# A change to a kernel

A Trainium2 kernel in raw Bass. Each change is traced through the code before it is run; then its result is given, and at the end why.

## The inputs

From the reference program:

~~~python
D_MODEL = 1024
BATCH = 1
SEQ = 512
DEPTH = 2
HEAD_DIM = 64
N_A_LAYERS = DEPTH // 2
N_B_LAYERS = DEPTH - N_A_LAYERS
MEM_LEN = 256
MEM_HEADS = 4
MEM_W = MEM_HEADS * HEAD_DIM
CONV_W = D_MODEL - MEM_W
CONV_K = 31
NSA_HEADS = (D_MODEL - MEM_W) // HEAD_DIM
NSA_W = NSA_HEADS * HEAD_DIM
NSA_KV_GROUPS = 2
HEADS_PER_GROUP = NSA_HEADS // NSA_KV_GROUPS
CMP_L = 32
CMP_STRIDE = 16
CMP_HID = 256
SEL_L = 64
N_SEL = 16
WIN = 512
Q_BLOCK = 128
D_FF = 4 * D_MODEL
KV_W = 6 * NSA_KV_GROUPS * HEAD_DIM
A_IN_W = 2 * CONV_W + MEM_W
B_IN_W = NSA_W + MEM_W + 3 * NSA_HEADS
DEPTH_2 = 1
RWKV_HEADS = 8
RWKV_WIDTH = RWKV_HEADS * HEAD_DIM
ATT_Q_HEADS = 8
ATT_KV_HEADS = 2
ATT_GROUP = ATT_Q_HEADS // ATT_KV_HEADS
ATT_WIDTH = ATT_Q_HEADS * HEAD_DIM
KV_WIDTH = ATT_KV_HEADS * HEAD_DIM
WINDOW = 128
BLOCK = 128
DECAY_LORA = 32
ICLR_LORA = 32
GATE_LORA = 96
D_FF_2 = 2816
N_BRANCH = 2
RMS_EPS = 1e-6
GN_EPS = 64e-5
ATT_COLS = ATT_WIDTH + 2 * KV_WIDTH
DEPTH_3 = 1
CHUNK = 64
def setup_inputs(seed=0):
    out = dict(first_inputs(seed))
    for name, value in second_inputs(seed + 1).items():
        if name != "x":
            out[name + "_2"] = value
    for name, value in third_inputs(seed + 2).items():
        if name != "x":
            out[name + "_3"] = value
    return out
def setup_inputs(seed=0):
    import zlib
    import numpy as np
    out = dict(_drawn_inputs(seed))
    spreads = {}
    factors = {'b_gate_b': 8.0, 'cmp_pe_k': 3.62, 'b_ada_3': 4.495, 'ssm_d_3': 5.839, 'b_glu_3': 6.192}
    for name, (base, spread) in spreads.items():
        noise = np.random.default_rng([zlib.crc32(name.encode()), seed]).standard_normal(out[name].shape)
        drawn = base * np.exp(spread * noise) if base else spread * noise
        out[name] = __import__('jax').numpy.asarray(drawn.astype(out[name].dtype))
    for name, factor in factors.items():
        out[name] = (out[name] * factor).astype(out[name].dtype)
    return out
~~~

## The kernel

This version passes the check below. Parts that the changes do not touch are left out, as marked.

~~~python
from contextlib import ExitStack
from typing import Callable, NamedTuple
import numpy as np
import concourse.bass as bass
from concourse import mybir
F = mybir.dt.float32
R = mybir.dt.float32r
I32 = mybir.dt.int32
ALU = mybir.AluOpType
ACT = mybir.ActivationFunctionType
AX = mybir.AxisListType
MUL, ADD, SUB, MAX, MIN = ALU.mult, ALU.add, ALU.subtract, ALU.max, ALU.min
class Clock:
    draft = True
    def __init__(self, sem, by=1):
        self.sem, self.by, self.n, self.of = sem, by, 0, {}
        self.named = set()
    def up(self, *name):
        self.n += self.by
        if name:
            self.mark(*name)
        return self.sem, self.by
    def mark(self, *name):
        assert name not in self.named, name
        self.named.add(name)
        self.of[name] = self.n
    def at(self, *name):
        return self.sem, (self.of.get(name, 0) if Clock.draft else self.of[name])
    def now(self):
        return self.sem, self.n
    def restart(self):
        self.n, self.named = 0, set()
class Ring:
    def __init__(self, tiles, former=None, at=0):
        self.former, self.at = former, at
        self.tiles, self.keys, self.n, self.given, self.slot = tiles, [], 0, {}, {}
    def take(self, *key):
        i, m = self.n, len(self.tiles)
        self.n += 1
        if Clock.draft:
            self.keys.append(key)
            self.slot[key] = self.tiles[i % m]
        assert self.keys[i] == key
        free = (None, 0) if i < m else self.given.get(self.keys[i - m], (None, 0))
        if i < m and self.former:
            free = self.former.last_of(self.at + i)
        assert Clock.draft or i < m or free[1], self.keys[i - m]
# ... lines 48 to 53 stand in the diff
    def of(self, *key):
        return self.slot.get(key, self.tiles[0]) if Clock.draft else self.slot[key]
    def give(self, clock, *key):
        up = clock.up(*key)
        self.given[key] = clock.now()
        return up
    def also(self, clock, *key):
        self.given[key] = clock.now()
# ... lines 62 to 64 left out
    def then_inc(self, sem, by):
        return self
# ... lines 67 to 70 left out
    def wait_ge(self, sem, v):
        if v > self.met.get(id(sem), 0):
            self.met[id(sem)] = v
            if self.eng is not None:
                self.eng.wait_ge(sem, v)
# ... lines 76 to 78 left out
    def mm(self, out, lhsT, rhs, start, stop):
        if self.eng is None:
            return IDLE
        return self.eng.matmul(out, lhsT, rhs, start=start, stop=stop, skip_group_check=True)
# ... lines 83 to 88 left out
    def f(self, out, src, func, bias=None, scale=1.0, accum=None):
        if self.eng is None:
            return IDLE
        kw = {} if accum is None else {"accum_out": accum}
        if bias is not None:
            kw["bias"] = bias
        return self.eng.activation(out, src, func, scale=scale, **kw)
class Vec(Seq):
    def tt(self, out, a, b, op):
        return IDLE if self.eng is None else self.eng.tensor_tensor(out, a, b, op)
# ... lines 99 to 106 left out
    def red(self, out, src, op, negate=False):
        if self.eng is None:
            return IDLE
        return self.eng.tensor_reduce(out, src, AX.X, op, negate=True) if negate else \
# ... lines 111 to 129 left out
def run(gen):
    for _ in gen:
        pass
class Next(NamedTuple):
    name: str
    gain: Callable
# ... lines 136 to 142 stand in the diff
        sem = lambda name: ctx.enter_context(nc.semaphore(name))
        self.P, self.C, self.D, self.G = Clock(sem("pe")), Clock(sem("act")), Clock(sem("dve")), Clock(sem("pool"))
        banks = [ctx.enter_context(nc.psum_tensor(f"bank{i}", [128, 512], F)) for i in range(8)]
        self.ps, self.po = Ring(banks[0:6]), Ring(banks[6:8])
# ... lines 147 to 150 left out
        self.raw = [sb(f"raw{i}", [128, 2048]) for i in range(self.NRAW)]
        self.lent_base = -(-nc.sbuf_base // 32) * 32
        self.whi = [sb(f"whi{i}", [128, 2048], R) for i in range(self.NSPL)]
        self.wlo = [sb(f"wlo{i}", [128, 2048], R) for i in range(self.NSPL)]
# ... lines 155 to 163 left out
        self.scr = Ring([sb(f"scr{i}", [128, 512]) for i in range(3)])
        self.sq = Ring([sb(f"sq{i}", [128, 512]) for i in range(2)])
        self.mods, self.mc, self.macc = sb("mods", [128, 48]), sb("mc", [128, 8]), sb("macc", [128, 512])
        self.act_base = -(-nc.sbuf_base // 32) * 32
        self.ah, self.al = sb("ah", [128, 8, 512], R), sb("al", [128, 8, 512], R)
        self.stage_base = -(-nc.sbuf_base // 32) * 32
        self.raw_in = [Clock(sem(f"raw_in{i}"), 16) for i in range(self.NRAW)]
        self.x_in = [Clock(sem(f"x_in{k}"), 16) for k in range(8)]
        self.small_in = {n: Clock(sem(f"in_{n}"), 16) for n in ("cst", "masks", "mem", "w2k", "w2v", "ssm")}
        self.gate_out = [Clock(sem(f"gate_out{i}"), 16) for i in range(2)]
        self.gate_in = [Clock(sem(f"gate_in{i}"), 16) for i in range(2)]
        self.u_in = [Clock(sem(f"u_in{i}"), 16) for i in range(2)]
        self.tab_out = {n: Clock(sem(f"tab_{n}"), 16) for n in ("zero", "XT", "TM", "WC")}
        self.stored = Clock(sem("stored"), 16)
        self.clocks = [self.P, self.C, self.D, self.G, *self.raw_in, *self.x_in, *self.small_in.values(),
                       *self.gate_out, *self.gate_in, *self.u_in, *self.tab_out.values(), self.stored]
# ... lines 180 to 186 stand in the diff
        return (ctx or self.ctx).enter_context(self.nc.sbuf_tensor(f"{name}_{self.n}", shape, dt))
    def tiles_at(self, base, end, shapes, rounded=()):
        out, o = {}, 0
        for n, shape in shapes.items():
            self.n += 1
            out[n] = self.nc.alloc_sbuf_tensor_at(f"{n}_{self.n}", [128, *shape], R if n in rounded else F,
                                                  offset=base + o)
            o += -(-4 * int(np.prod(shape)) // 32) * 32
        assert base + o <= end, base + o - end
        return out
# ... lines 197 to 203 left out
    def p(self, name, j=0, n=1):
        o, _ = PAR[name]
        return self.par[:, o + j:o + j + n]
# ... lines 207 to 213 stand in the diff
        if Clock.draft:
            self.loads.append((kind, src, kt, nw, after, gain))
        return i, self.raw[i % self.NRAW][:, 0:kt * nw].rearrange("p (k n) -> p k n", k=kt)
    def slab(self, W, r0, kt, c0, nw, after=None, gain=None):
        src = W[r0:r0 + kt * 128, c0:c0 + nw].rearrange("(k p) n -> p k n", p=128)
# ... lines 219 to 228 stand in the diff
            if other is not own and (banks or own is not self.P):
# ... lines 230 to 232 left out
    def sync(self, s):
        for i, (kind, src, kt, nw, after, gain) in enumerate(self.loads):
            slot = i % self.NRAW
# ... lines 236 to 243 left out
            s.dma(dst, src).then_inc(*self.raw_in[slot].up(i))
        for k in range(8):
            s.wait_ge(*self.C.at("y", k))
# ... lines 247 to 266 stand in the diff
                    g.tt(w, w, gain(k).unsqueeze(2).to_broadcast([128, 4, nw]), MUL).then_inc(*G.up())
                g.wait_ge(*G.now())
            for c in range(0, m, 1024):
                s = slice(c, min(c + 1024, m))
                g.ts(hi[:, s], raw[:, s], 1.0, MUL, 0.0, ADD).then_inc(*G.up())
            g.wait_ge(*G.now())
# ... lines 273 to 278 left out
    def lin(self, e, name, W, r0, kt, cols, act, ready=None, staggered=True, after=None,
            between=None, gain=None, start=0, behind=None, ahead=None, held=None, unread=0):
        P = self.P
        per = 2048 // (kt * 128) if kt in (1, 2, 4, 8) else 2
        n = start
        while n < len(cols):
# ... lines 285 to 287 left out
            hi, lo, split = self.slab(W, r0, kt, cols[n], 128 * m, (lambda n=n: held(n)) if held else after, gain)
# ... lines 289 to 316 left out
    def lin_opening(self, e, parts, act, high, low, order=range(8), unread=0):
        P, rows, slabs = self.P, [], []
        for name, n0, W, cols in parts:
            hi, lo, split = self.slab(W, 0, 8, cols[0], 128 * len(cols))
# ... lines 321 to 326 left out
        for k in order:
            ah, al = act(k)
            e.wait_ge(*high(k))
            for name, n, bank, hi, lo, s, split in rows:
                e.wait_ge(*split)
                e.mm(bank[:, :], hi[:, k, s], ah, k == order[0], False)
                e.mm(bank[:, :], lo[:, k, s], ah, False, False)
            e.wait_ge(*low(k))
            for name, n, bank, hi, lo, s, split in rows:
                t = e.mm(bank[:, :], hi[:, k, s], al, False, k == order[-1])
# ... lines 337 to 343 stand in the diff
        banks = []
        for t in range(nt):
# ... lines 346 to 349 left out
        for k0 in range(0, kt, step):
            hi, lo, split = self.slab(W, r0 + 128 * k0, step, c0, nw, after, gain)
# ... lines 352 to 356 left out
            for k, t in order:
                ah, al = act(k0 + k, t)
# ... lines 359 to 374 left out
        bank, free = self.ps.take(name, "sum")
# ... lines 376 to 380 left out
    def squares_pe(self, e, name, kt, n, unread=0):
        bank, free = self.ps.take(name, "sum")
# ... lines 383 to 398 left out
    def root_act(self, a, name, n, d, eps, after, ring=None):
# ... lines 400 to 423 left out
    def running_sum_pe(self, e, name, after, ring=None):
        bank, free = (ring or self.ps).take(name, "sum")
# ... lines 426 to 428 left out
    def roots_pe(self, e, name, after, by_token, ring=None):
# ... lines 430 to 485 left out
    def scaled_dve(self, d, name, x, gain, kt, n, hi, lo, free, bias=None, amid=None):
        D = self.D
# ... lines 488 to 507 left out
    def high_act(self, a, name, kt, n, hi, free, bias=None, amid=None):
# ... lines 509 to 518 left out
    def headnorm_roots_act(self, a, name, src, nt, ready, ss, sq, scale=1.0 / 64, eps=None):
        C = self.C
# ... lines 521 to 538 left out
        D = self.D
# ... lines 540 to 560 left out
        return dict(p=[self.sb("p", [128, 512], F, sc) for _ in range(self.NP)],
                    pt=[self.sb("pt", [128, 512], F, sc) for _ in range(self.NT - 2)] + self.sq.tiles,
                    st=self.sb("st", [128, self.NSM, 4, 2], F, sc))
    def small_of(self, T, i, n=1):
        t = T["st"][:, i // 2 % self.NSM, :, :]
        return [t[:, c, i % 2:i % 2 + n] for c in range(4)]
    def stream(self, e, bank, n, cols=None):
        for _ in range(n):
# ... lines 569 to 571 left out
        bank, free = self.nsa_b.take(name, "cs", qi)
# ... lines 573 to 580 left out
        bank, free = self.nsa_t.take(name, "cs turned", qi)
# ... lines 582 to 595 left out
        D, nm = self.D, self.cmp_s[:, 0, :]
        bank = self.nsa_b.of(name, "cs", qi)[:, 0:384].rearrange("p (h n) -> p h n", h=12)
        d.wait_ge(*self.P.at(name, "cs", qi))
        d.red(nm, bank, MAX, negate=True).then_inc(*D.up())
# ... lines 600 to 603 left out
        D = self.D
# ... lines 605 to 619 left out
    def attention_pe(self, e, name, units, T, ready, streams={}, blocks=0, lag=0, rings=None):
        P, (sr, tr) = self.P, rings or (self.ps, self.ps)
# ... lines 622 to 679 left out
        for free in (*sr.last(4), *tr.last(2)) if rings else ():
            e.wait_ge(*free)
    def attention_act(self, a, name, units, T, out, blocks=0, lag=0, rings=None):
        C, (sr, tr) = self.C, rings or (self.ps, self.ps)
# ... lines 684 to 713 left out
    def attention_dve(self, d, name, units, T, out=None, between=None, blocks=0, lag=0, rings=None):
        D, (sr, tr) = self.D, rings or (self.ps, self.ps)
# ... lines 716 to 798 left out
                        h1=[sb("h1", [128, 2, 64], F, s2) for _ in range(2)],
# ... lines 800 to 821 left out
            return dict(hh=self.sb("hh", [128, 2, 4, 512], R, sc), hl=self.sb("hl", [128, 2, 4, 512], R, sc),
                        gt=[self.sb("gt", [128, 512], F, sc) for _ in range(4)])
# ... lines 824 to 856 left out
        P, C, D = self.P, self.C, self.D
        banks = []
# ... lines 859 to 872 left out
        bank, free = self.ps.take("cv", j)
# ... lines 874 to 902 left out
        D, last = self.D, [None, None]
        banks = [self.po.of("taps", i) for i in range(2)]
# ... lines 905 to 937 left out
        bank, free = self.po.take("xin", "opening")
# ... lines 939 to 943 left out
    def conformer_pe(self, e):
        P, C, D = self.P, self.C, self.D
        W, A = self.A["a_w_in"][0], self.A
# ... lines 947 to 998 left out
        P, C, D = self.P, self.C, self.D
# ... lines 1000 to 1101 left out
        P, C, D = self.P, self.C, self.D
# ... lines 1103 to 1200 left out
    def residual_dve(self, d, name, scale, nxt=None, squares=True):
# ... lines 1202 to 1211 left out
        i, self.ada_n = self.ada_n, self.ada_n + 1
# ... lines 1213 to 1219 left out
        bank, free = self.ps.take("ada", n)
# ... lines 1221 to 1225 left out
    def ada_dve(self, d):
        D = self.D
        i, self.ada_d = self.ada_d, self.ada_d + 1
# ... lines 1229 to 1231 left out
        if part < 2:
# ... lines 1233 to 1237 left out
            for k in range(4):
# ... lines 1239 to 1244 left out
                t.then_inc(*(D.up() if k < 3 else D.up("ada part", n, part)))
            self.raw_free[r] = D.now()
            return
# ... lines 1248 to 1257 stand in the diff
                             for kind, W in (("gate", gate), ("value", up))])
                    continue
                for kind, W in (("gate", gate), ("value", up)):
                    if W is not None:
                        later = (lambda: [normed(3 if opening else 7)]) if g or (gate and p0) else None
                        cols = [W[1] + 128 * c for c in groups[g][p0:p0 + 2]]
                        self.lin(e, (name, kind, g, p0), W[0], 0, 8, cols, self.xact, normed,
                                 between=None if g or p0 or (gate and kind == "value") else between, after=later,
                                 unread=5 if g == p0 == 0 and name in ("mlp0", "mlp1", "ffn2") and W is (gate or up) else 0)
        def second(g):
            u, end = g % 2, last and g == len(groups) - 1
            self.lin(e, (name, "down", g), down, 512 * g, len(groups[g]), [128 * n for n in range(8)],
                     lambda k: (T["hh"][:, u, k, :], T["hl"][:, u, k, :]),
                     lambda k: self.D.at(name, "h", g, k), False,
                     behind=(lambda n: self.sums_behind_pe(e, last, n)) if end else None)
        for g in range(len(groups) + 1):
            if g < len(groups):
                first(g)
                if g == len(groups) - 1:
                    self.P.mark("used", name)
                if ada:
                    self.ada_pe(e)
            if g:
                second(g - 1)
                if ada and g < len(groups):
                    self.ada_pe(e)
    def relu_act(self, a, name, T, g, p0):
        for i in range(p0, p0 + 2):
            gt = T["gt"][i][:, :]
# ... lines 1287 to 1292 left out
    def relu_dve(self, d, name, T, g, p0):
        for i in range(p0, p0 + 2):
# ... lines 1295 to 1298 left out
            d.stt(T["gt"][i][:, :], self.ps.of(*key)[:, :], 0.0, self.rb[:, :], MAX, MUL).then_inc(
                *self.ps.give(self.D, *key))
            self.D.mark(name, "relu", g, i)
        for i in range(p0, p0 + 2):
# ... lines 1303 to 1309 stand in the diff
            if rooted:
                a.wait_ge(*D.at(name, "rooted", g, i))
                a.f(gt, gt, ACT.Silu).then_inc(*C.up(name, "silu", g, i))
            else:
                a.wait_ge(*P.at(*key))
                if g:
# ... lines 1316 to 1328 stand in the diff
                key = ((name, "gate", g, p0), i - p0)
                d.wait_ge(*P.at(*key))
                if g:
                    d.wait_ge(*D.at(name, "made", g - 1, i))
                d.tt(T["gt"][i][:, :], self.ps.of(*key)[:, :], self.rb[:, :], MUL).then_inc(*self.ps.give(D, *key))
                D.mark(name, "rooted", g, i)
        for i in pair:
            s, free = self.scr.take(name, "h", g, i)
            key = ((name, "value", g, p0), i - p0)
            d.wait_ge(*free)
            d.wait_ge(*P.at(*key))
            d.wait_ge(*C.at(name, "silu", g, i))
            d.tt(s[:, :], T["gt"][i][:, :], self.ps.of(*key)[:, :], MUL).then_inc(*self.ps.give(D, *key))
            if rooted:
# ... lines 1343 to 1357 stand in the diff
                else:
                    self.relu_act(a, name, T, g, p0)
        if squares:
            self.sums_act_in_psum(a, name, len(groups) - 1, nxt)
    def sums_act_in_psum(self, a, name, g, nxt):
        C = self.C
# ... lines 1364 to 1378 left out
    def sums_dve_in_psum(self, d, name, g, n, nxt):
        C, D = self.C, self.D
        def low(k):
# ... lines 1382 to 1386 left out
        def square(k):
# ... lines 1388 to 1390 left out
            if k > 1:
                d.wait_ge(*D.at(name, "xsq", k - 1))
            d.tt(self.rb[:, :], self.rb[:, :], self.sq.of(name, "xsq", k)[:, :], ADD).then_inc(
# ... lines 1394 to 1398 left out
                    square(k)
# ... lines 1400 to 1410 stand in the diff
                    else:
                        self.relu_dve(d, name, T, g, p0)
                    if turns:
                        turns(g)
                if ada:
                    self.ada_dve(d)
            if g:
                end = g == len(groups)
                if end:
                    D.mark(name, "rb free")
                for n in range(8):
                    key = ((name, "down", g - 1), n)
                    d.wait_ge(*P.at(*key))
                    d.wait_ge(*D.at(name, "sum", g - 2, n) if g > 1 else (None, 0))
                    bank = self.ps.of(*key)
                    if end and squares:
                        add(d, n, bank, bank[:, :]).then_inc(*D.up(name, "x", n))
                        self.sums_dve_in_psum(d, name, g - 1, n, nxt)
# ... lines 1429 to 1436 stand in the diff
                    self.ada_dve(d)
# ... lines 1438 to 1442 left out
    def relu_mlp_act(self, a, l, nxt, last=None):
# ... lines 1444 to 1449 left out
    def relu_mlp_dve(self, d, l, nxt, amid=None):
        name = f"mlp{l}"
        self.roots_dve(d, f"n{name}", False)
        add = lambda d, n, bank, out: d.tt(out, self.x[:, n, :], bank[:, :], ADD)
        self.mlp_dve(d, name, False, 32, self.mlp1_t[l], add, True, True, True, nxt, amid=amid)
# ... lines 1455 to 1470 left out
        P, T, banks = self.P, self.cmp_t, []
# ... lines 1472 to 1487 left out
        P, C, T = self.P, self.C, self.cmp_t
        bank, free = self.ps.take(name, "cmp")
# ... lines 1490 to 1502 left out
        P, D = self.P, self.D
        bank, free = self.ps.take("cmpk", "keys")
# ... lines 1505 to 1520 left out
        C, kb = self.C, self.cmp_t["kb"]
# ... lines 1522 to 1532 left out
        P, C, D = self.P, self.C, self.D
# ... lines 1534 to 1539 left out
        P, C = self.P, self.C
        a.wait_ge(*P.at("cmpk", "keys"))
        src = self.ps.of("cmpk", "keys")[:, 0:64].rearrange("p (g n) -> p g n", g=2)[:, :, 0:31]
# ... lines 1543 to 1553 left out
        T = self.cmp_t
# ... lines 1555 to 1561 left out
        C, D, T = self.C, self.D, self.cmp_t
        bank, ss = self.ps.of("cmpk", "cmp"), self.sm[0:31, 0:2]
# ... lines 1564 to 1591 left out
        return dict(nt=4, ss=self.bss[i], sq=self.sq.tiles), lambda t: self.bq[:, t, 512 * i:512 * i + 512]
# ... lines 1593 to 1600 left out
    def nsa_pe(self, e):
        P, C, D, A = self.P, self.C, self.D, self.A
        W = A["b_w_in"][0]
# ... lines 1604 to 1834 left out
    def some(gen, n):
        for _ in range(n):
            if next(gen, 0) == 0:
                return
# ... lines 1839 to 1851 left out
    def mixer2_pe(self, e):
        P, C, D, A, m = self.P, self.C, self.D, self.A, self.m2
        W, normed = A["w_in_2"][0], lambda k: D.at("nmix2", k)
        self.lin(e, "shift", W, 0, 8, [128 * n for n in range(12)] + [1472, 1600], self.xact, normed,
                 between=self.roots_once(e, "nmix2", "ffn1", True))
# ... lines 1857 to 1874 left out
        self.attention_pe(e, "swa", self.swa_units(), self.swa_at, [C.at("swk", "turned", 1)], {0: 6, 2: 8})
# ... lines 1876 to 1882 stand in the diff
            bank, free = self.po.take("mrg2", "unread")
# ... lines 1884 to 2137 left out
    def layout3(self):
# ... lines 2139 to 2161 left out
        rest = self.tiles_at(R + 6 * 8192, R + 6 * 8192 + 4 * NSSM + 3200, dict(H0=[4, 65], H1=[4, 65], Y1=[8, 2, 32]))
        self.H, self.Y1 = [rest["H0"], rest["H1"]], rest["Y1"]
# ... lines 2164 to 2170 stand in the diff
        at = lambda o, n, m: self.macc[:, o:o + n * m].rearrange("p (a b) -> p a b", b=m)
        shared = dict(st=self.macc[:, 400:432], z=at(432, 4, 4), t=at(448, 4, 4))
# ... lines 2173 to 2234 left out
    def opening_pe(self, e, T, parts):
        self.factors_pe(e, T)
        self.lin_opening(e, parts, self.xact, lambda k: self.C.at(T["name"], "hi", k), lambda k: self.D.at(T["name"], k),
                         unread=7 if T is self.ln1 else 0)
# ... lines 2239 to 2396 left out
    def ln1_act(self, a):
# ... lines 2398 to 2400 left out
        for k in range(9):
            if k < 8:
                a.wait_ge(*self.D.at("nffn3", "first", k))
                a.f(self.x[:, k, :], self.scr.of("nffn3", k)[:, :], ACT.Identity, scale=g[:, k:k + 1],
# ... lines 2405 to 2416 stand in the diff
            self.last_dve(d)
            d.tt(s[:, :], s[:, :], nmr, ADD).then_inc(*D.up(name, "first", k))
        first(0)
        for k in range(8):
# ... lines 2421 to 2431 left out
            R = self.factor_dve(d, T, 3)
# ... lines 2433 to 2468 left out
    def mixer3_pe(self, e):
# ... lines 2470 to 2484 left out
        bank, free = self.st_a.take("st", "unread", 1)
# ... lines 2486 to 2492 stand in the diff
            self.lin(e, "glu", A["w_glu_3"][0], 0, 4, [128 * n for n in range(4)],
                     lambda k: (self.ah[:, 4 + k, :], self.al[:, 4 + k, :]), lambda k: D.at("glu", "lo", k), after=second)
# ... lines 2495 to 3096 left out
            d.tt(gr, gr, w, ADD).then_inc(*D.up("ssm", j, "turn"))
# ... lines 3098 to 3115 stand in the diff
        self.relu_mlp_pe(e, 0, "out0")
# ... lines 3117 to 3783 left out
PAR, NPAR = _place(list(_PARW.items()))
_SSMW = dict(a_re=16, a_im=16, log_dt=16, b_re=256, b_im=256, c_re=256, c_im=256)
SSM, NSSM = _place(list(_SSMW.items()))
# ... lines 3787 to 3848 left out
~~~

## The check

Each version is built for the chip and then run in the instruction-level simulator with its race detector on. The run must end, and the outputs must be finite and agree with the reference within bounds. A version can fail by a data race, a semaphore race, a deadlock, NaN or inf, wrong values, a read of memory that it has not written, or a refusal by the build. The simulator fills memory that was never written with NaN and refuses most reads of bytes that still belong to an earlier tile.

## Change 1, to the kernel above

~~~diff
--- before.py
+++ after.py
@@ -48,6 +48,9 @@
         return self.slot[key], free
     def last(self, m):
         return [self.given.get(key, (None, 0)) for key in self.keys[self.n - m:self.n]]
+    def room(self, *key):
+        i, m = (0 if Clock.draft else self.keys.index(key)), len(self.tiles)
+        return self.given.get(self.keys[i - m], (None, 0)) if i >= m else (None, 0)
     def last_of(self, tile):
         i = self.n - 1 - (self.n - 1 - tile) % len(self.tiles)
         return self.given.get(self.keys[i], (None, 0))
@@ -136,7 +139,7 @@
     used: str
     late: bool
 class Net:
-    NRAW, NSPL = 3, 3
+    NRAW, NSPL, PIECES = 3, 3, 12
     def __init__(self, nc, ctx, A, out):
         self.nc, self.ctx, self.A, self.out = nc, ctx, A, out
         self.n = 0
@@ -180,7 +183,8 @@
         self.rings = [self.ps, self.po, self.nsa_s, self.nsa_t, self.nsa_b, self.st_s, self.st_a, self.st_o, self.st_m, self.scr, self.sq]
         c, self.rt = self.c, self.sm[:, 56:60]
         self.ident, self.ones = c("ident"), c("ones")
-        self.loads, self.raw_free, self.split_free, self.ada_at, self.u_before, self.query_load = [], {}, {}, {}, {}, {}
+        self.loads, self.raw_free, self.piece_free, self.ada_at, self.u_before, self.query_load = [], {}, {}, {}, {}, {}
+        self.split_at, self.pair_at, self.pair_first = {}, {}, {}
         self.layout()
     def sb(self, name, shape, dt=F, ctx=None):
         self.n += 1
@@ -207,7 +211,7 @@
     def restart(self):
         for x in (*self.clocks, *self.rings):
             x.restart()
-        self.n_load = self.n_split = self.ada_n = self.ada_d = 0
+        self.n_load = self.n_split = self.n_piece = self.n_pair = self.ada_n = self.ada_d = 0
     def load(self, kind, src, kt, nw, after, gain=None):
         i = self.n_load
         self.n_load += 1
@@ -219,10 +223,154 @@
         self.load("split", src, kt, nw, after, gain)
         j = self.n_split
         self.n_split += 1
-        hi, lo = (t[j % self.NSPL][:, 0:kt * nw].rearrange("p (k n) -> p k n", k=kt) for t in (self.whi, self.wlo))
+        q = self.split_at[j] = self.pieces(4, 4)
+        hi, lo = (t[q // 4 % self.NSPL][:, 0:kt * nw].rearrange("p (k n) -> p k n", k=kt) for t in (self.whi, self.wlo))
         return hi, lo, self.G.at("split", j)
-    def slab_done(self):
-        self.split_free[self.n_split - 1] = self.P.now()
+    def slab_done(self, j=None):
+        q = self.split_at[self.n_split - 1 if j is None else j]
+        for i in range(q, q + 4):
+            self.piece_free[i] = self.P.now()
+    def pieces(self, n, align=1):
+        while self.n_piece % align:
+            self.piece_free[self.n_piece] = self.free_piece(self.n_piece)
+            self.n_piece += 1
+        self.n_piece += n
+        return self.n_piece - n
+    def free_piece(self, q):
+        return self.piece_free.get(q - self.PIECES, (None, 0))
+    def piece(self, tiles, q):
+        t = tiles[q // 4 % self.NSPL][:, 512 * (q % 4):512 * (q % 4) + 512]
+        return t.rearrange("p (k n) -> p k n", k=4)
+    BLOCKS = "A11", "A12", "S1", "S2", "A22", "S4", "S3"
+    OPENS, CLOSES = (0, 1, 2, 4), (1, 4, 5, 6)
+    def block_of(self, s, name):
+        w = self.raw[self.pair_at[s][0] % self.NRAW][:, :].rearrange("p (k n) -> p k n", k=8)
+        at = dict(A11=w[:, 0:4, 0:128], A12=w[:, 4:8, 0:128], A21=w[:, 0:4, 128:256], A22=w[:, 4:8, 128:256])
+        four = lambda t: t[:, :].rearrange("p (k n) -> p k n", k=4)
+        at.update(S3=at["A21"], S1=four(self.sums_t[0]), S2=four(self.sums_t[1]), S4=four(self.sums_t[2]))
+        return at[name]
+    def token_block(self, n, k):
+        if n in (3, 4, 6):
+            i = (3, 4, 6).index(n)
+            return self.tok_t["hi"][i][:, k, :], self.tok_t["lo"][i][:, k, :]
+        row, c = {0: (k, 0), 1: (4 + k, 0), 2: (k, 256), 5: (4 + k, 256)}[n]
+        return self.ah[:, row, c:c + 256], self.al[:, row, c:c + 256]
+    def pair_pe(self, e, key, W, c0, after=None, first=False):
+        P, C, D = self.P, self.C, self.D
+        src = W[0:1024, c0:c0 + 256].rearrange("(k p) n -> p k n", p=128)
+        i, _ = self.load("pairs", src, 8, 256, after)
+        s, self.n_pair = self.n_pair, self.n_pair + 1
+        q = self.pieces(7)
+        self.pair_at[s] = i, q
+        banks = []
+        for n in range(3):
+            bank, free = self.ps.take(key, n)
+            e.wait_ge(*free)
+            banks.append(bank)
+        a, c, b, m = banks[0][:, 0:256], banks[0][:, 256:512], banks[1][:, 0:256], banks[2][:, 0:256]
+        for n, out in enumerate((b, a, c, b, m, c, b)):
+            e.wait_ge(*D.at("low", s, n))
+            if first and n in (2, 3, 4, 6):
+                e.wait_ge(*D.at(key[0], "tokens", n))
+            if n == 3:
+                e.wait_ge(*C.at(key, "P1"))
+            elif n == 5:
+                e.wait_ge(*C.at(key, "P5"))
+            elif n == 6:
+                e.wait_ge(*C.at(key, "U2"))
+            hi, lo = self.piece(self.whi, q + n), self.piece(self.wlo, q + n)
+            for k in range(4):
+                xh, xl = self.token_block(n, k)
+                e.mm(out, hi[:, k, :], xh, k == 0 and n in self.OPENS, False)
+                e.mm(out, hi[:, k, :], xl, False, False)
+                t = e.mm(out, lo[:, k, :], xh, False, k == 3 and n in self.CLOSES)
+            t.then_inc(*P.up(key, "product", n))
+            self.piece_free[q + n] = P.now()
+    def pair_sums_pool(self, g, s):
+        G, D, b = self.G, self.D, lambda name: self.block_of(s, name)
+        used = lambda name: D.at("low", s - 1, self.BLOCKS.index(name)) if s else (None, 0)
+        g.wait_ge(*used("S1"))
+        g.tt(b("S1"), b("A22"), b("A21"), ADD).then_inc(*G.up("sum", s, "S1"))
+        g.wait_ge(*G.now())
+        g.tt(b("S3"), b("A11"), b("A21"), SUB).then_inc(*G.up("sum", s, "S3"))
+        g.wait_ge(*used("S2"))
+        g.tt(b("S2"), b("S1"), b("A11"), SUB).then_inc(*G.up("sum", s, "S2"))
+        g.wait_ge(*used("S4"))
+        g.wait_ge(*G.now())
+        g.tt(b("S4"), b("A12"), b("S2"), SUB).then_inc(*G.up("sum", s, "S4"))
+    def pair_high_act(self, a, s):
+        i, q = self.pair_at.get(s, (0, 0))
+        for n, name in enumerate(self.BLOCKS):
+            a.wait_ge(*self.free_piece(q + n))
+            a.wait_ge(*(self.raw_in[i % self.NRAW].at(i) if name[0] == "A" else self.G.at("sum", s, name)))
+            a.f(self.piece(self.whi, q + n), self.block_of(s, name), ACT.Copy).then_inc(*self.C.up("high", s, n))
+            yield
+    def pair_low_dve(self, d, s):
+        i, q = self.pair_at.get(s, (0, 0))
+        for n, name in enumerate(self.BLOCKS):
+            d.wait_ge(*self.C.at("high", s, n))
+            d.tt(self.piece(self.wlo, q + n), self.block_of(s, name), self.piece(self.whi, q + n).bitcast(F),
+                 SUB).then_inc(*self.D.up("low", s, n))
+            self.raw_free[i] = self.D.now()
+            yield
+    def pair_parts_act(self, a, key, m1, m2, free1, free2):
+        P, C = self.P, self.C
+        X, Y, Z = (self.ps.of(key, n) for n in range(3))
+        a.wait_ge(*P.at(key, "product", 0))
+        a.wait_ge(*free1)
+        a.f(m1[:, 0:256], Y[:, 0:256], ACT.Copy).then_inc(*C.up(key, "P1"))
+        yield
+        a.wait_ge(*P.at(key, "product", 2))
+        a.wait_ge(*free2)
+        a.f(m2[:, 256:512], X[:, 256:512], ACT.Copy).then_inc(*C.up(key, "P5"))
+        yield
+        a.wait_ge(*P.at(key, "product", 3))
+        a.f(m1[:, 256:512], Y[:, 0:256], ACT.Copy).then_inc(*C.up(key, "U2"))
+        yield
+        a.wait_ge(*P.at(key, "product", 4))
+        a.f(m2[:, 0:256], Z[:, 0:256], ACT.Copy).then_inc(*self.ps.give(C, key, 2))
+        C.mark(key, "P4")
+        yield
+    def pair_first_dve(self, d, key, m1):
+        d.wait_ge(*self.C.at(key, "U2"))
+        d.wait_ge(*self.P.at(key, "product", 5))
+        d.tt(m1[:, :], m1[:, :], self.ps.of(key, 0)[:, :], ADD).then_inc(*self.ps.give(self.D, key, 0))
+    def pair_second_dve(self, d, key, m2):
+        d.wait_ge(*self.C.at(key, "P4"))
+        d.wait_ge(*self.P.at(key, "product", 6))
+        m = m2[:, :].rearrange("p (h t) -> p h t", h=2)
+        u = self.ps.of(key, 1)[:, 0:256].unsqueeze(1).to_broadcast([128, 2, 256])
+        d.tt(m, m, u, ADD).then_inc(*self.ps.give(self.D, key, 1))
+    def token_values(self):
+        v, w = self.tok_t["v"]
+        return v[:, :, 0:256], v[:, :, 256:512], w[:, :, 0:256], w[:, :, 256:512]
+    def token_value_act(self, a, name, k, src, shift):
+        a.f(self.tok_t["v"][k // 4][:, k % 4, :], src, ACT.Identity, bias=shift).then_inc(*self.C.up(name, "token value", k))
+    def token_sums_dve(self, d, name):
+        D, (v11, v12, v21, v22) = self.D, self.token_values()
+        d.wait_ge(*self.C.at(name, "token value", 7))
+        d.tt(v11, v12, v11, SUB).then_inc(*D.up(name, "sum of tokens", 2))
+        d.wait_ge(*D.now())
+        d.tt(v12, v22, v12, SUB).then_inc(*D.up(name, "sum of tokens", 6))
+        d.wait_ge(*D.now())
+        d.tt(v22, v22, v11, SUB).then_inc(*D.up(name, "sum of tokens", 3))
+        d.wait_ge(*D.now())
+        d.tt(v21, v21, v22, SUB).then_inc(*D.up(name, "sum of tokens", 4))
+    def token_parts(self, n):
+        v11, v12, v21, v22 = self.token_values()
+        src = {2: v11, 3: v22, 4: v21, 6: v12}[n]
+        if n == 2:
+            return src, self.ah[:, 0:4, 256:512], self.al[:, 0:4, 256:512]
+        i = (3, 4, 6).index(n)
+        return src, self.tok_t["hi"][i][:, :, :], self.tok_t["lo"][i][:, :, :]
+    def tokens_high_act(self, a, name, n):
+        src, hi, _ = self.token_parts(n)
+        a.wait_ge(*self.D.at(name, "sum of tokens", n))
+        a.f(hi, src, ACT.Copy).then_inc(*self.C.up(name, "tokens", n))
+    def tokens_low_dve(self, d, name, n):
+        src, hi, lo = self.token_parts(n)
+        d.wait_ge(*self.C.at(name, "tokens", n))
+        d.tt(lo, src, hi.bitcast(F), SUB).then_inc(*self.D.up(name, "tokens", n))
     def barrier(self, e, own, name, banks=False):
         own.mark("end", name)
         for other in (self.P, self.C, self.D):
@@ -247,20 +395,25 @@
             s.dma(self.out[128 * k:128 * k + 128, :], self.x[:, k, :]).then_inc(*self.stored.up())
         s.wait_ge(*self.stored.now())
     def gpsimd(self, g):
-        G, j, stick = self.G, 0, True
+        G, j, pair, stick = self.G, 0, 0, True
         for i, (kind, src, kt, nw, after, gain) in enumerate(self.loads):
             if kind == "ssm" and stick:
                 stick = False
                 self.stick_pool(g)
-            if kind != "split":
+            if kind not in ("split", "pairs"):
                 continue
             m, slot = kt * nw, i % self.NRAW
-            raw, hi, lo = self.raw[slot], self.whi[j % self.NSPL], self.wlo[j % self.NSPL]
             for w in after() if after else ():
                 g.wait_ge(*w)
             g.wait_ge(*self.raw_in[slot].at(i))
-            if j >= self.NSPL:
-                g.wait_ge(*self.split_free.get(j - self.NSPL, (None, 0)))
+            if kind == "pairs":
+                self.pair_sums_pool(g, pair)
+                pair += 1
+                continue
+            q = self.split_at[j]
+            raw, hi, lo = self.raw[slot], self.whi[q // 4 % self.NSPL], self.wlo[q // 4 % self.NSPL]
+            for p in range(q, q + 4):
+                g.wait_ge(*self.free_piece(p))
             if gain:
                 for k in range(0, kt, 4):
                     w = raw[:, nw * k:nw * k + 4 * nw].rearrange("p (k n) -> p k n", k=4)
@@ -337,7 +490,7 @@
                 if k == order[-1]:
                     t.then_inc(*P.up(name, n))
         for j in slabs:
-            self.split_free[j] = P.now()
+            self.slab_done(j)
     def lin_tok(self, e, name, W, r0, kt, c0, nw, act, nt, ready=None, between=None, gain=None, after=None,
                 amid=None):
         P = self.P
@@ -1248,10 +1401,17 @@
         d.wait_ge(*self.P.at("ada", n))
         d.tt(self.mods[:, 4 * n:4 * n + 4], self.ps.of("ada", n)[:, 0:4], self.p("b_ada", 4 * n, 4), ADD).then_inc(
             *self.ps.give(D, "ada", n))
-    def mlp_pe(self, e, name, gate, up, down, nt, T, ada, between=None, opening=None, last=None):
+    def mlp_pe(self, e, name, gate, up, down, nt, T, ada, between=None, opening=None, last=None, pairs=None):
         normed = lambda k: self.D.at(f"n{name}", k)
         groups = self.mlp_groups(nt)
+        def paired(g):
+            for p0 in range(0, len(groups[g]), 2):
+                for kind, W in (("gate", gate), ("value", up)):
+                    self.pair_first.setdefault(name, self.n_pair)
+                    self.pair_pe(e, (name, kind, g, p0), W[0], W[1] + 128 * groups[g][p0], pairs, g == 1 and not p0 and kind == "gate")
         def first(g):
+            if pairs and g:
+                return paired(g)
             for p0 in range(0, len(groups[g]), 2):
                 if opening and g == p0 == 0:
                     opening([((name, kind, 0, 0), 0, W[0], [W[1], W[1] + 128])
@@ -1303,7 +1463,7 @@
             d.wait_ge(*self.C.at(name, "hh", g, i))
             d.tt(T["hl"][:, g % 2, i, :], T["gt"][i][:, :], T["hh"][:, g % 2, i, :].bitcast(F), SUB).then_inc(
                 *self.D.up(name, "h", g, i))
-    def gated_act(self, a, name, T, g, pair, p0, rooted):
+    def gated_act(self, a, name, T, g, pair, p0, rooted, amid=None):
         P, C, D = self.P, self.C, self.D
         for i in pair:
             key, gt = ((name, "gate", g, p0), i - p0), T["gt"][i][:, :]
@@ -1316,13 +1476,114 @@
                     a.wait_ge(*D.at(name, "made", g - 1, i))
                 a.f(gt, self.ps.of(*key)[:, :], ACT.Silu).then_inc(*self.ps.give(C, *key))
                 C.mark(name, "silu", g, i)
+        if amid:
+            amid()
         for i in pair:
-            if g > 1:
-                a.wait_ge(*P.at((name, "down", g - 2), 7))
-            a.wait_ge(*D.at(name, "made", g, i))
-            a.f(T["hh"][:, g % 2, i, :], self.scr.of(name, "h", g, i)[:, :], ACT.Copy).then_inc(
-                *C.up(name, "hh", g, i))
-    def gated_dve(self, d, name, T, g, pair, p0, rooted):
+            self.hidden_high_act(a, name, T, g, i)
+    def hidden_high_act(self, a, name, T, g, i):
+        if g > 1:
+            a.wait_ge(*self.P.at((name, "down", g - 2), 7))
+        a.wait_ge(*self.D.at(name, "made", g, i))
+        a.f(T["hh"][:, g % 2, i, :], self.scr.of(name, "h", g, i)[:, :], ACT.Copy).then_inc(
+            *self.C.up(name, "hh", g, i))
+    def hidden_low_dve(self, d, name, T, g, i):
+        d.wait_ge(*self.C.at(name, "hh", g, i))
+        d.tt(T["hl"][:, g % 2, i, :], self.scr.of(name, "h", g, i)[:, :], T["hh"][:, g % 2, i, :].bitcast(F),
+             SUB).then_inc(*self.scr.give(self.D, name, "h", g, i))
+    def paired_silu_act(self, a, name, T, g, i):
+        gt = T["gt"][i][:, :]
+        a.wait_ge(*self.D.at(name, "gate", g, i))
+        a.f(gt, gt, ACT.Silu).then_inc(*self.C.up(name, "silu", g, i))
+    def paired_act(self, a, name, T, g, tiles, more):
+        D, some, s = self.D, self.some, self.pair_first.get(name, 0) + 4 * (g - 1)
+        for p0 in range(0, len(tiles), 2):
+            pair = (p0, p0 + 1)
+            m = [T["gt"][i] for i in pair]
+            parts = self.pair_parts_act(a, (name, "gate", g, p0), *m, *(D.at(name, "made", g - 1, i) for i in pair))
+            s += 1
+            high = self.pair_high_act(a, s)
+            some(parts, 1)
+            if p0:
+                self.hidden_high_act(a, name, T, g, p0 - 2)
+                self.hidden_high_act(a, name, T, g, p0 - 1)
+            some(high, 1)
+            some(parts, 1)
+            some(high, 1)
+            some(parts, 1)
+            some(high, 1)
+            some(parts, 1)
+            run(high)
+            keys = [(name, "h", g, i) for i in pair]
+            parts = self.pair_parts_act(a, (name, "value", g, p0), *(self.scr.of(*k) for k in keys),
+                                        *(self.scr.room(*k) for k in keys))
+            s += 1
+            within = p0 + 2 < len(tiles)
+            high = self.pair_high_act(a, s)
+            some(parts, 1)
+            for i in pair:
+                self.paired_silu_act(a, name, T, g, i)
+            some(high, within)
+            some(parts, 1)
+            some(high, within)
+            some(parts, 1)
+            some(high, within)
+            some(parts, 1)
+            if within or more:
+                some(high, 4 if within else 3)
+        for i in pair:
+            self.hidden_high_act(a, name, T, g, i)
+        if more:
+            run(high)
+    def paired_dve(self, d, name, T, g, tiles, more):
+        C, D, some, s = self.C, self.D, self.some, self.pair_first.get(name, 0) + 4 * (g - 1)
+        def made(p0):
+            for i in (p0, p0 + 1):
+                up = self.scr.of(name, "h", g, i)
+                if i > p0:
+                    self.pair_second_dve(d, (name, "value", g, p0), up)
+                d.wait_ge(*C.at(name, "silu", g, i))
+                d.wait_ge(*D.now())
+                d.tt(up[:, :], T["gt"][i][:, :], up[:, :], MUL).then_inc(*D.up(name, "made", g, i))
+        for p0 in range(0, len(tiles), 2):
+            m1, m2 = T["gt"][p0], T["gt"][p0 + 1]
+            s += 1
+            low = self.pair_low_dve(d, s)
+            if p0:
+                made(p0 - 2)
+                some(low, 2)
+                self.hidden_low_dve(d, name, T, g, p0 - 2)
+                self.hidden_low_dve(d, name, T, g, p0 - 1)
+                some(low, 2)
+            else:
+                some(low, 4)
+            self.pair_first_dve(d, (name, "gate", g, p0), m1)
+            D.mark(name, "gate", g, p0)
+            run(low)
+            s += 1
+            low = self.pair_low_dve(d, s)
+            self.pair_second_dve(d, (name, "gate", g, p0), m2)
+            D.mark(name, "gate", g, p0 + 1)
+            up = [self.scr.take(name, "h", g, i)[0] for i in (p0, p0 + 1)]
+            within = p0 + 2 < len(tiles)
+            if within:
+                some(low, 4)
+            self.pair_first_dve(d, (name, "value", g, p0), up[0])
+            if within:
+                run(low)
+        made(p0)
+        yield
+        for i in (p0, p0 + 1):
+            if more:
+                some(low, 1)
+            yield
+            if more:
+                some(low, 1)
+            self.hidden_low_dve(d, name, T, g, i)
+            yield
+        if more:
+            for _ in low:
+                yield
+    def gated_dve(self, d, name, T, g, pair, p0, rooted, amid=None):
         P, C, D = self.P, self.C, self.D
         if rooted:
             for i in pair:
@@ -1343,15 +1604,28 @@
                 d.wait_ge(*D.now())
                 d.tt(s[:, :], s[:, :], self.rb[:, :], MUL).then_inc(*D.up())
             D.mark(name, "made", g, i)
+        if amid:
+            amid()
         for i in pair:
-            d.wait_ge(*C.at(name, "hh", g, i))
-            d.tt(T["hl"][:, g % 2, i, :], self.scr.of(name, "h", g, i)[:, :], T["hh"][:, g % 2, i, :].bitcast(F),
-                 SUB).then_inc(*self.scr.give(D, name, "h", g, i))
-    def mlp_act(self, a, name, gated, nt, T, rooted, squares, nxt, extra=None):
+            self.hidden_low_dve(d, name, T, g, i)
+    def mlp_act(self, a, name, gated, nt, T, rooted, squares, nxt, extra=None, pairs=False):
         groups = self.mlp_groups(nt)
         for g in range(len(groups)):
             if extra:
                 extra(g)
+            if pairs and g:
+                self.paired_act(a, name, T, g, groups[g], g + 1 < len(groups))
+                continue
+            if pairs:
+                self.gated_act(a, name, T, 0, (0, 1), 0, rooted)
+                for n in (3, 6, 4):
+                    self.tokens_high_act(a, name, n)
+                def amid():
+                    run(self.pair_high_act(a, self.pair_first.get(name, 0)))
+                    a.wait_ge(*self.P.at((name, "value", 0, 2), 1))
+                    self.tokens_high_act(a, name, 2)
+                self.gated_act(a, name, T, 0, (2, 3), 2, rooted, amid)
+                continue
             for p0 in range(0, len(groups[g]), 2):
                 if gated:
                     self.gated_act(a, name, T, g, range(p0, min(p0 + 2, len(groups[g]))), p0, rooted)
@@ -1400,11 +1674,22 @@
         if n == 7:
             square(6)
             square(7)
-    def mlp_dve(self, d, name, gated, nt, T, add, rooted, squares, ada, nxt, turns=None, amid=None):
+    def mlp_dve(self, d, name, gated, nt, T, add, rooted, squares, ada, nxt, turns=None, amid=None, pairs=False):
         P, C, D = self.P, self.C, self.D
         groups = self.mlp_groups(nt)
         for g in range(len(groups) + 1):
-            if g < len(groups):
+            rest = iter(())
+            if pairs and 0 < g < len(groups):
+                rest = self.paired_dve(d, name, T, g, groups[g], g + 1 < len(groups))
+                next(rest)
+            elif pairs and g == 0:
+                self.gated_dve(d, name, T, 0, (0, 1), 0, rooted)
+                self.token_sums_dve(d, name)
+                for n in (3, 6, 4):
+                    self.tokens_low_dve(d, name, n)
+                run(self.pair_low_dve(d, self.pair_first.get(name, 0)))
+                self.gated_dve(d, name, T, 0, (2, 3), 2, rooted, lambda: self.tokens_low_dve(d, name, 2))
+            elif g < len(groups):
                 for p0 in range(0, len(groups[g]), 2):
                     if gated:
                         self.gated_dve(d, name, T, g, range(p0, min(p0 + 2, len(groups[g]))), p0, rooted)
@@ -1429,8 +1714,10 @@
                         continue
                     add(d, n, bank, self.x[:, n, :]).then_inc(*self.ps.give(D, *key))
                     D.mark(name, "sum", g - 1, n)
+                    next(rest, None)
                     if end:
                         D.mark(name, "x", n)
+                run(rest)
                 if end and amid:
                     amid()
                 if ada and not end:
@@ -1876,7 +2163,7 @@
         self.barrier(e, P, "swa")
         wkv = WkvPe(self, e)
         self.rwkv_order(wkv)
-        assert Clock.draft or self.n_split % 3 == self.RWKV_SLOT, self.n_split
+        assert Clock.draft or self.n_piece // 4 % 3 == self.RWKV_SLOT, self.n_piece
         def last():
             run(wkv.post(3))
             self.barrier(e, P, "rwkv")
@@ -2164,7 +2451,15 @@
         self.tables = self.nc.dram_tensor("tables_3", (4, 3, 128, 2048), F).ap()
         self.mrg3 = self.merge_tiles(R + 4 * 6144, end, 0, [None, t["yS"]])
         self.layout_norms()
+        self.layout_pairs()
         self.gates3 = self.nc.dram_tensor("gates_3", (16, 128, 512), F).ap()
+    def layout_pairs(self):
+        R, block = self.stage_base, [4, 256]
+        t = self.tiles_at(R, R + 8192, dict(h0=block, l0=block), ("h0", "l0"))
+        t.update(self.tiles_at(R + 6 * 8192, 229344, dict(h1=block, l1=block, h2=block, l2=block, s=[512]), ("h1", "l1", "h2", "l2")))
+        v = [self.tiles_at(R + 8192 * i, R + 8192 * i + 8192, dict(v=[4, 512]))["v"] for i in (2, 4)]
+        self.tok_t = dict(hi=[t[f"h{i}"] for i in range(3)], lo=[t[f"l{i}"] for i in range(3)], v=v)
+        self.sums_t = [*self.sq.tiles, t["s"]]
     def mod(self, i, k):
         return self.mods[:, 8 * i + k:8 * i + k + 1]
     def layout_norms(self):
@@ -2405,12 +2700,15 @@
                     bias=b[:, k:k + 1]).then_inc(*self.C.up("ln1", "x", k))
             if k:
                 self.normed_high_act(a, self.ln1, k - 1, lambda k: self.mod(3, k), self.P.at("used", "out3"))
+                self.token_value_act(a, "ffn3", k - 1, self.scr.of("nffn3", k - 1)[:, :], self.mod(3, k - 1))
     def ln1_dve(self, d):
         D, T, name = self.D, self.ln1, "nffn3"
         self.ln1_stats_dve(d)
         def first(k):
             s, free = self.scr.take(name, k)
             d.wait_ge(*free)
+            if k > 2:
+                d.wait_ge(*self.C.at("ffn3", "token value", k - 3))
             r = self.factor_dve(d, T, 0)
             d.tt(s[:, :], self.x[:, k, :], r, MUL).then_inc(*D.up())
             nmr = self.factor_dve(d, T, 1)
@@ -2486,7 +2784,7 @@
         e.wait_ge(*free)
         self.stream(e, bank, 14).then_inc(*self.st_a.give(P, "st", "unread", 1))
         self.barrier(e, P, "stick", True)
-        assert Clock.draft or self.n_split % 3 == self.MERGE_SLOT, self.n_split
+        assert Clock.draft or self.n_piece // 4 % 3 == self.MERGE_SLOT, self.n_piece
         first = lambda: [P.at("st", "a", 31), P.at("ssm", 2, "y")]
         second = lambda: [D.at("st", "lw", 31), P.at("ssm", 3, "y")]
         def glu():
@@ -3098,18 +3396,19 @@
     def ffn3_pe(self, e):
         W = self.A["w_ffn_in_3"][0]
         self.mlp_pe(e, "ffn3", (W, 0), (W, 2816), self.A["w_ffn_out_3"][0], 22, self.mlp1_t[0], False,
-                    opening=lambda parts: self.opening_pe(e, self.ln1, parts), last=self.ln2)
+                    opening=lambda parts: self.opening_pe(e, self.ln1, parts), last=self.ln2,
+                    pairs=lambda: [self.P.at("nffn3", "xsq", 7)])
         self.factors_pe(e, self.ln2)
     def ffn3_act(self, a):
         self.ln1_act(a)
-        self.mlp_act(a, "ffn3", True, 22, self.mlp1_t[0], False, False, None)
+        self.mlp_act(a, "ffn3", True, 22, self.mlp1_t[0], False, False, None, pairs=True)
         self.norm_squares_act(a, self.ln2)
         self.ln2_act(a)
     def ffn3_dve(self, d):
         self.ln1_dve(d)
         self.ln2_weights_dve(d)
         add = lambda d, n, bank, out: d.stt(out, bank[:, :], self.mod(5, n), self.x[:, n, :], MUL, ADD)
-        self.mlp_dve(d, "ffn3", True, 22, self.mlp1_t[0], add, False, False, False, None)
+        self.mlp_dve(d, "ffn3", True, 22, self.mlp1_t[0], add, False, False, False, None, pairs=True)
         self.ln2_dve(d)
     def tensor(self, e):
         self.conformer_pe(e)
~~~

### Trace

1. The hunks in order.
 - `Ring.room` returns the release of a key's slot.
 - `PIECES` = 12: `whi`/`wlo` (3 tiles of 2048) become 12 pieces of 512. `piece_free` replaces `split_free`.
 - `pair_pe`, `pair_sums_pool`, `pair_high_act`, `pair_low_dve`, the `pair_*` combiners and the `token_*` helpers are new. They use 3 `ps` banks, both `sq` tiles, `raw`, `whi`/`wlo`, and `ah`/`al` columns 256:512.
 - `gpsimd` handles kind `"pairs"`; `lin_opening` calls `slab_done(j)`.
 - `mlp_pe/act/dve` gain `pairs`; `gated_*` gain `amid`; `paired_act/dve` are new.
 - Two slot asserts now use `n_piece // 4`.
 - `layout_pairs` places token tiles; `ln1` writes token values and has one more `scr` wait; `ffn3` turns pairs on.

2. Is the algebra right? `A12` is `w[:, 4:8, 0:128]`, which is block 12 of the transposed weights. S1=A21+A22, S2=S1−A11, S3=A11−A21, S4=A12−S2. The tokens become T1=B12−B11, T3=B22−B12, T2=B22−T1, and `v21 - v22` = B21−T2, the negated T4. The outputs `(b, a, c, b, m, c, b)` leave a=P2, c=P5+P3, m=−P4 and b=P1, then U2, then U3. `m1` = [P1|U2]+[a|c] gives C11, C12. `m2` = [−P4|P5]+U3 gives C21, C22. All four match Winograd's form, and P5 is copied before product 5 adds to c.

3. Do the PSUM flags hold? `OPENS` is (0,1,2,4). The Trainium skill's PSUM page says that a first matmul clears the bits of the whole bank, not its data. Product 2 opens c in bank 0, where a lies, but only product 1 writes a, and it has finished. Products 3 and 6 continue b in bank 1, which only product 0 opens. Product 5 continues c after its bits were set. No partial sum is lost.

4. Bank collisions: product 3 waits for `"P1"`, 5 for `"P5"`, 6 for `"U2"`. ACT reads bank 2 after product 4, whose writes were the last there. DVE reads bank 0 after product 5 while product 6 writes bank 1, and bank 1 after product 6. Each reader and writer of one bank is separated by a named wait.

5. Piece reuse. Slab q writes q..q+6; the next starts at q+7, so its n=5,6 reuse the current slab's pieces 0,1. ACT reaches them after the fourth part, which waits for product 4. A group of 4 tiles uses 28 pieces, and its two down slabs 8, so alignment holds. The last group uses 14; `pieces(4, 4)` pads two and passes their release on. Low pieces are written by DVE after `"high"`, hence after the same PE release.

6. Raw tiles and sums. Pool writes S1, waits, writes S3 over A21, then S2, waits, then S4. The next slab's S1, S2, S4 wait for `"low", s - 1`. `raw_free` ends at the seventh low, which follows every high, and the highs follow every Pool sum. The next DMA therefore comes after the ACT and Pool reads too, and the new ACT wait on `raw_in` cannot meet a later increment.

7. Slab numbers: 22 tiles give groups 4,4,4,4,4,2. Groups 1 to 4 use s=0..15 and group 5 uses 16,17. `paired_act` starts at 4(g−1) and prepares one ahead. In the last trip s becomes 18, but `some(high, 0)` and `more` False never start that generator. DVE matches.

8. Does group 0 deadlock? ACT: pair (0,1), tokens 3,6,4, silus of (2,3), seven highs of slab 0, wait for value (0,2) tile 1, tokens 2, hidden highs. DVE: pair (0,1), token sums, lows 3,6,4, lows of slab 0, made (2,3), low of tokens 2, hidden lows. Slab 0's pieces need the opening value slab and gate (0,2), both consumed before the silus return. No wait needs a later act of its own engine. `ah` columns 256:512 are overwritten only after value (0,2) has read them.

9. Does the group boundary deadlock? ACT does three highs of the next gate slab, then the hidden highs, then four. Pieces n=0..3 reuse value (g,2) pieces 3..6; n=4..6 reuse the first down slab. DVE performs low 4 in the trip n=4, after adding down tiles 0..3, so PE can finish that slab. Hidden lows fall at n=1 and n=3, and need the ACT copies that precede high 3. Inside a group, DVE's four lows need high 3, after part 4 (product 4), which asks for nothing from those lows. The cycle is open everywhere.

10. `scr` has three tiles. Up tile h(g,3) reuses h(g,0), whose low DVE issues in the p0=2 gate segment, before the value parts need it; ACT takes that wait through `room`. DVE's `made` waits on its own clock before multiplying. `gt` writes wait for `"made", g - 1`. In `ln1`, tile k waits for token value k−3, the added reader. The last three token values precede the silu that `made` awaits before writing the slot.

11. `ps` ring: a pair takes three banks out of six. X and Y are given by DVE after the last reads, Z by ACT; each ACT read of X or Y precedes a product that DVE awaits. Down tiles 0..5 reuse the gate and value banks of p0=2, all released before DVE enters the down loop.

12. Do the `sq` tiles conflict with the norm? Pool's pair work waits for `self.P.at("nffn3", "xsq", 7)`, the last norm square on PE by its name; the marking line is left out. The later `ln2` squares are issued after `mlp_act`; their waits are left out, but they need final x, whose adds follow every DVE low.

13. Space: h0/l0 take 8192 bytes at R, v two blocks at R+16384 and R+32768, the rest 18432 bytes from R+49152, asserted against 229344. R, the address of `mlp1_t[0]` and `layout_norms` are left out, so the total cannot be formed. If `hh` begins at R+8192, its 16384 bytes and those of `hl` put v exactly on their second halves; group 1 writes those only after DVE's `made`, which follows the last token low. The offsets fit that placement, but the lines do not print it.

14. Operand rules: at most one PSUM tensor input per DVE instruction; Pool touches only SBUF; pieces and blocks are both [128,4,128]; 256 output columns stay in one bank.

15. Weighing: no printed line yields a fault. The riskiest new access is the token tiles over stage memory. Against earlier PE reads, the `"used", "out3"` wait before the first token value orders it; against group 1, the `made` order does. An unseen neighbour there remains the main doubt. The forecast is that the version passes.

Verdict before the run: it passes the check (chance of passing: 76 in 100).

### Result

The version passed the check. It also gave the right result on a Trainium2 chip.

## Why change 1 passed

A near version failed with a data race:

~~~text
PsumBankConflict: PSUM bank conflict (core 0): Activation READ(bank0) and the earlier PE WRITE(bank0) both use PSUM bank 0, partitions 0-31, and nothing orders them: the earlier instruction is PE instruction #14804 and engine Activation is only synchronized with PE instructions through #14792.
Prior Instruction I-16731 :  PE Matmult out=[dt.float32@bank0_set+256:[[512, 128], [1, 256]]] in=[dt.float32r@h1_219_159_set+768:[[1024, 128], [1, 256]], dt.float32r@wlo0_7_set+384:[[2048, 128], [1, 128]]] start_tensor_calc=False stop_tensor_calc=True tile_size=(128, 128) tile_position=(0, 0)  update:S[pe]++1
[cut]
~~~

From that version to this one:

~~~diff
--- before.py
+++ after.py
@@ -264,9 +264,9 @@
         self.pair_at[s] = i, q
         banks = []
-        for n in range(2):
+        for n in range(3):
             bank, free = self.ps.take(key, n)
             e.wait_ge(*free)
             banks.append(bank)
-        a, c, b, m = (bank[:, 256 * h:256 * h + 256] for bank in banks for h in range(2))
+        a, c, b, m = banks[0][:, 0:256], banks[0][:, 256:512], banks[1][:, 0:256], banks[2][:, 0:256]
         for n, out in enumerate((b, a, c, b, m, c, b)):
             e.wait_ge(*D.at("low", s, n))
@@ -316,5 +316,5 @@
     def pair_parts_act(self, a, key, m1, m2, free1, free2):
         P, C = self.P, self.C
-        X, Y = self.ps.of(key, 0), self.ps.of(key, 1)
+        X, Y, Z = (self.ps.of(key, n) for n in range(3))
         a.wait_ge(*P.at(key, "product", 0))
         a.wait_ge(*free1)
@@ -329,5 +329,6 @@
         yield
         a.wait_ge(*P.at(key, "product", 4))
-        a.f(m2[:, 0:256], Y[:, 256:512], ACT.Copy).then_inc(*C.up(key, "P4"))
+        a.f(m2[:, 0:256], Z[:, 0:256], ACT.Copy).then_inc(*self.ps.give(C, key, 2))
+        C.mark(key, "P4")
         yield
     def pair_first_dve(self, d, key, m1):
~~~

The easiest place to break is `pair_parts_act`. ACT copies U2 from `Y[:, 0:256]` after product 3, while PE goes straight on to product 4, whose only waits are on weight and token lows.

The near version took two banks and put `m` in the second half of `Y`'s bank. Its message shows a PE write at `bank0_set+256` from `h1` at +768, which is token set 1, product 4, k = 3, with the stop flag. A product is 4 × 3 = 12 matmuls, so #14804 ends product 4 and #14792 ends product 3. The unordered ACT read is therefore very likely the U2 copy; the message does not print that instruction.

The rule, from the message and the Trainium skill's PSUM page, is that two engines may not touch one bank and quadrant unordered, even at disjoint columns.

Here `for n in range(3)` and `m = banks[2][:, 0:256]` move product 4 to its own bank. ACT's copy of `Z[:, 0:256]` after product 4 releases it. The other pairs are held by the PE waits on `"P1"`, `"P5"` and `"U2"`, and by DVE reading `X` after product 5 and `Y` after product 6.

The trace in hindsight. The forecast was right. Step 4 decided it: its bank-by-bank account is sound, though it never singles out product 4 running beside the U2 copy, the pair that failed in the near version.

Step 9 has one false count: "after adding down tiles 0..3". `next(rest, None)` follows the add in each trip, so low 4 comes after tiles 0..4. The absence of a cycle survives, since the second down slab reuses pieces older than that gate slab needs.

Steps 12 and 13 rested partly on left-out lines: where `"xsq"` is marked, the `ln2` waits, and the stage addresses. Step 13's 16384 and 18432 bytes recount correctly. The pass settles those doubts for this layout, and the right result on the chip agrees.

To carry over. When PSUM outputs of several products are packed into shared banks, check for each copy-out which later matmul may already run, and compare bank and quadrant rather than columns.
